# A change to a kernel

A Trainium2 kernel in raw Bass. Each change is traced through the code before it is run; then its result is given, and at the end why.

## The inputs

From the reference program:

~~~python
D_MODEL = 1024
BATCH = 1
SEQ = 256
DEPTH = 2
HEAD_DIM = 64
ROT_DIM = HEAD_DIM // 4
ROPE_THETA = 500000.0
Q_BLOCK = 128
NEG = -1e30
EPS = 1e-6
NSA_HEADS = 8
NSA_GROUPS = 2
NSA_REP = NSA_HEADS // NSA_GROUPS
CMP_LEN = 32
CMP_STRIDE = 16
CMP_HIDDEN = 256
SEL_LEN = 64
SEL_BLOCKS = 16
WINDOW = 512
DSA_HEADS = 8
IDX_HEADS = 8
IDX_DIM = 64
DSA_TOPK = 256
PEER_HEADS = 8
PEER_QDIM = 256
N_KEYS = 128
N_EXPERTS = N_KEYS * N_KEYS
PEER_HALF_TOPK = 16
PEER_TOPK = 16
PEER_TOKEN_BLOCK = 128
PLE_DIM = 256
MIX_A = NSA_HEADS * HEAD_DIM
MIX_B = DSA_HEADS * HEAD_DIM
IN_SIZES = (
    MIX_A,
    6 * NSA_GROUPS * HEAD_DIM,
    3 * NSA_HEADS,
    MIX_B,
    2 * HEAD_DIM,
    IDX_HEADS * IDX_DIM,
    IDX_DIM,
    IDX_HEADS,
    2 * D_MODEL,
)
IN_COLS = sum(IN_SIZES)
kernel_name = 'hybrid_nsa_dsa_peer_ple'
_drawn_inputs = setup_inputs
def setup_inputs(seed: int = 0) -> dict:
    key = jax.random.key(seed)
    ks = jax.random.split(key, 24)
    f32 = jnp.float32
    L = DEPTH
    def nrm(k, shape, scale):
        return jax.random.normal(k, shape, f32) * scale
    def gain(k, shape):
        return 1.0 + 0.05 * jax.random.normal(k, shape, f32)
    offset = jax.random.randint(ks[2], (BATCH, 1), 0, 1024, dtype=jnp.int32)
    positions = offset + jnp.arange(SEQ, dtype=jnp.int32)[None, :]
    return {
        'x': nrm(ks[0], (BATCH, SEQ, D_MODEL), 1.0),
        'p': nrm(ks[1], (DEPTH, BATCH, SEQ, PLE_DIM), 1.0),
        'positions': positions,
        'attn_norm': gain(ks[3], (L, D_MODEL)),
        'w_in': nrm(ks[4], (L, D_MODEL, IN_COLS), D_MODEL ** -0.5),
        'nsa_qk_gain': gain(ks[5], (L, 4, HEAD_DIM)),
        'cmp_pos': nrm(ks[6], (L, 2, CMP_LEN, HEAD_DIM), 0.1),
        'cmp_w1': nrm(ks[7], (L, 2, CMP_LEN * HEAD_DIM, CMP_HIDDEN), (CMP_LEN * HEAD_DIM) ** -0.5),
        'cmp_w2': nrm(ks[8], (L, 2, CMP_HIDDEN, HEAD_DIM), CMP_HIDDEN ** -0.5),
        'dsa_qk_gain': gain(ks[9], (L, 2, HEAD_DIM)),
        'w_branch_a': nrm(ks[10], (L, MIX_A, D_MODEL), MIX_A ** -0.5),
        'w_branch_b': nrm(ks[11], (L, MIX_B, D_MODEL), MIX_B ** -0.5),
        'w_out': nrm(ks[12], (L, D_MODEL, D_MODEL), 0.5 * D_MODEL ** -0.5),
        'ffn_norm': gain(ks[13], (L, D_MODEL)),
        'peer_wq': nrm(ks[14], (L, D_MODEL, PEER_HEADS * PEER_QDIM), D_MODEL ** -0.5),
        'peer_sub_keys': nrm(ks[15], (L, 2, N_KEYS, PEER_QDIM // 2), (PEER_QDIM // 2) ** -0.5),
        'peer_u': nrm(ks[16], (L, N_EXPERTS, D_MODEL), D_MODEL ** -0.5),
        'peer_v': nrm(ks[17], (L, N_EXPERTS, D_MODEL), PEER_HEADS ** -0.5),
        'ple_w': nrm(ks[18], (L, PLE_DIM, D_MODEL), PLE_DIM ** -0.5),
        'ple_gate_w': nrm(ks[19], (L, D_MODEL, D_MODEL), D_MODEL ** -0.5),
        'ple_norm': gain(ks[20], (L, D_MODEL)),
    }
def setup_inputs(seed=0):
    import zlib
    import numpy as np
    out = dict(_drawn_inputs(seed))
    spreads = {}
    factors = {'nsa_qk_gain': 3.166, 'dsa_qk_gain': 2.887}
    for name, (base, spread) in spreads.items():
        noise = np.random.default_rng([zlib.crc32(name.encode()), seed]).standard_normal(out[name].shape)
        drawn = base * np.exp(spread * noise) if base else spread * noise
        out[name] = jnp.asarray(drawn.astype(out[name].dtype))
    for name, factor in factors.items():
        out[name] = (out[name] * factor).astype(out[name].dtype)
    return out
~~~

## The kernel

This version passes the check below. Parts that the changes do not touch are left out, as marked.

~~~python
from contextlib import ExitStack
import concourse.bass as bass
from concourse import mybir
F32 = mybir.dt.float32
BF16 = mybir.dt.bfloat16
I32 = mybir.dt.int32
U32 = mybir.dt.uint32
ALU = mybir.AluOpType
ACT = mybir.ActivationFunctionType
AX = mybir.AxisListType
P = 128
DEPTH, SEQ, D = 2, 256, 1024
NT = SEQ // P
NK = D // P
HD = 64
HEADS = 8
ROT2 = HD // 8
EPS = 1e-6
NEG = -1e30
GONE = -3e38
SCALE = HD ** -0.5
CMP_STRIDE, CMP_LEN, NCMP = 16, 32, 15
CP = 16
TOPK_ROUNDS = 64 // 8
PICKS = 16
NKEYS = 128
PLE = 256
C_NQ, C_KS, C_KW, C_DQ, C_KB, C_IQ, C_IK = 0, 512, 640, 768, 1280, 1344, 1856
C_VS, C_VW, C_CK, C_CV, C_VB, C_NG, C_IW = 1920, 2048, 2176, 2304, 2432, 2496, 2520
ROW = 2528
ROPE_SLOTS, NORM_SLOTS = 30, 21
ROW_BLOCKS = [(b * 512, min(512, ROW - b * 512)) for b in range((ROW + 511) // 512)]
BLK = 1024
B_ROW = 0
B_GATE = B_ROW + 4 * len(ROW_BLOCKS)
B_W1 = B_GATE + 16
B_BR = B_W1 + 8
B_OUT = B_BR + 8
B_WQ = B_OUT + 8
B_EXP = B_WQ + 16
NCHUNK = 128
B_PLEW = B_EXP + 2 * NCHUNK
B_PLEG = B_PLEW + 2
RING = 4
PAIRS = -(-(B_PLEG + 8) // 2)
PAIRS += -PAIRS % RING
BODY = RING
Q_GA, Q_GF, Q_GAIN, Q_CGAIN = 0, 8, 16, 16 + NORM_SLOTS * HD
Q_POS = Q_CGAIN + HD
Q_W2 = Q_POS + 32
Q_SUB = Q_W2 + 4 * HD
Q_PT = Q_SUB + 2 * NKEYS
Q_PLEN = Q_PT + 2 * SEQ
NPARAM = Q_PLEN + D
T_NQ, T_DQ, T_IQ, T_KS, T_KW, T_KB, T_IK = 0, 4, 8, 12, 14, 16, 17
T_SRC = [c + 128 * j for c in (C_NQ, C_DQ, C_IQ) for j in range(4)]
ITEMS = [(b, t, hf) for b in range(3) for t in range(NT) for hf in range(2)]
def build(nc, x_in, stream, params, positions, inv_freq, out):
    ctx = ExitStack()
    with ctx:
        def sb(name, shape, dt=F32):
            return ctx.enter_context(nc.sbuf_tensor(name, shape, dt))
        layer_sems = []
        def sem(name, cleared=True):
            s = ctx.enter_context(nc.semaphore(name))
            if cleared:
                layer_sems.append(s)
            return s
        ps = ctx.enter_context(nc.psum_tensor("ps", [P, 8, 512], F32))
        x = sb("x", [P, NT, D])
        hT = sb("hT", [P, NK, SEQ])
        ring = sb("ring", [P, RING, 2, BLK])
        par = sb("par", [P, NPARAM])
        ident = sb("ident", [P, P])
        iota = sb("iota", [P, P])
        causal = sb("causal", [P, SEQ])
        cmask = sb("cmask", [P, NT, CP])
        cneg = sb("cneg", [P, NT, CP])
        headmask = sb("headmask", [P, HEADS])
        minus_half = sb("minus_half", [P, NT * NORM_SLOTS])
        zero16 = sb("zero16", [P, 512], BF16)
        cos = sb("cos", [P, NT + 1, ROT2])
        sin = sb("sin", [P, NT + 1, ROT2])
        small = sb("small", [P, 512])
        pickT = sb("pickT", [P, 3, SEQ])
        onehot1 = sb("onehot1", [P, 2, 4, P])
        onehot2 = sb("onehot2", [P, 2, 4, P])
        act = onehot1[:, 0, :, :].rearrange("p a b -> p (a b)").rearrange("p (b t) -> p b t", b=2)
        wgt = onehot1[:, 1, :, :].rearrange("p a b -> p (a b)").rearrange("p (b t) -> p b t", b=2)
        big = sb("big", [P, SEQ * NKEYS])
        G = big[:, :].rearrange("p (t i) -> p t i", t=SEQ)
        used = [0]
        def carve(n, *dims, **kw):
            a = big[:, used[0]:used[0] + n]
            used[0] += n
            assert used[0] <= SEQ * NKEYS
            return a.rearrange(*dims, **kw) if dims else a
        xn = carve(NT * D, "p (t d) -> p t d", t=NT)
        rows = carve(NT * ROW, "p (t c) -> p t c", t=NT)
        tmp = carve(NT * NORM_SLOTS * HD)
        qkT = carve(18 * SEQ, "p (s t) -> p s t", s=18)
        gateT = carve(16 * SEQ, "p (m t) -> p m t", m=16)
        Z = carve(2 * 16 * 2 * CP, "p (v j g n) -> p v j g n", v=2, j=16, g=2)
# ... lines 104 to 114 left out
        kdup = carve(NT * 6 * P, "p (t s c) -> p t s c", t=NT, s=6)
        used[0] = over
        sm = carve(2 * 4 * SEQ, "p (i h s) -> p i h s", i=2, h=4)
        prob = carve(2 * 4 * SEQ, "p (i h s) -> p i h s", i=2, h=4)
        probT = carve(2 * 2 * 512, "p (i b c) -> p i b c", i=2, b=2)
        pc = carve(NT * P, "p (t c) -> p t c", t=NT)
        y = carve(2 * NT * 512, "p (m t c) -> p m t c", m=2, t=NT)
        o_tmp = carve(512)
        peak_attention = used[0]
        used[0] = NT * D
        yT = carve(2 * 4 * SEQ, "p (m k t) -> p m k t", m=2, k=4)
        mergedT = carve(NK * SEQ, "p (k t) -> p k t", k=NK)
        gate_prod = carve(2 * SEQ)
        assert used[0] <= NT * D + NT * ROW + NT * NORM_SLOTS * HD
        used[0] = NT * D
        qPT = carve(16 * SEQ, "p (c t) -> p c t", c=16)
        keyscore = carve(NT * 16 * NKEYS, "p (t c n) -> p t c n", t=NT, c=16)
        keyrest = carve(NT * 16 * NKEYS, "p (t c n) -> p t c n", t=NT, c=16)
        top1 = carve(NT * 16 * PICKS, "p (t c k) -> p t c k", t=NT, c=16)
        idx1 = carve(NT * 16 * PICKS, "p (t c k) -> p t c k", t=NT, c=16)
# ... lines 135 to 141 left out
        expo = carve(NT * 128, "p (t h k) -> p t h k", t=NT, h=HEADS)
        used[0] = NT * D
        pw = carve(NT * D, "p (t d) -> p t d", t=NT)
        gate = carve(NT * D, "p (t d) -> p t d", t=NT)
        junk = carve(D)
        idx1u = idx1.bitcast(U32)
        pos2u = pos2.bitcast(U32)
        whichu = which.bitcast(U32)
        ss = small[:, 0:2]
        rstd = small[:, 2:4]
        psq = small[:, 4:6]
        prstd = small[:, 6:8]
        ms = small[:, 8:50].rearrange("p (t s) -> p t s", t=NT)
        msr = small[:, 50:92].rearrange("p (t s) -> p t s", t=NT)
# ... lines 156 to 170 left out
        def bank(b, lo=0, hi=512):
            return ps[:, b, lo:hi]
# ... lines 173 to 177 left out
        pair_full = [sem(f"pair_full{s}", False) for s in range(RING)]
        pair_free = sem("pair_free", False)
# ... lines 180 to 183 left out
        params_in = sem("params_in")
# ... lines 185 to 235 left out
        hot_ready = sem("hot_ready")
        g_ps = sem("g_ps")
        g_ready = sem("g_ready")
        act_ps = sem("act_ps")
        act_ready = sem("act_ready")
        wgt_ready = sem("wgt_ready")
        wgt_used = sem("wgt_used")
        pw_ps = sem("pw_ps")
        pw_ready = sem("pw_ready")
        pg_ps = sem("pg_ps")
        pg_ready = sem("pg_ready")
        ENGINES = 4
        block = ctx.enter_context(nc.Block())
        @block.sync
        def _(sp):
# ... lines 251 to 253 left out
            for s in range(RING):
                sp.dma_start(ring[:, s, :, :], stream[s]).then_inc(pair_full[s], 16)
            with sp.Fori(1, DEPTH * PAIRS // RING) as turn:
                for s in range(RING):
                    need = sp.snap(turn * RING + (s + 1 - RING))
                    src = sp.snap(turn * RING + s)
                    sp.wait_ge(pair_free, need)
                    sp.dma_start(ring[:, s, :, :],
                                 stream[bass.ds(src, 1)].rearrange("o p b c -> p (o b) c")).then_inc(pair_full[s], 16)
            sp.wait_ge(layer_go, DEPTH)
            sp.dma_start(out.rearrange("o (t p) d -> p (o t) d", p=P), x[:, :, :]).then_inc(out_dma, 16)
            sp.wait_ge(out_dma, 16)
        @block.gpsimd
        def _(g):
# ... lines 268 to 289 left out
            with g.Fori(0, DEPTH) as layer:
# ... lines 291 to 294 left out
                g.drain().then_inc(layer_done, 1)
                g.wait_ge(layer_done, layer * ENGINES + ENGINES)
                g.sem_inc(layer_over, 1)
                for s in layer_sems:
# ... lines 299 to 301 left out
        def _(a):
# ... lines 303 to 307 left out
            def norm_squares():
                for t in range(NT):
                    a.activation(junk, x[:, t, :], ACT.Square, accum_out=ss[:, t:t + 1])
                    a.drain()
                a.drain().then_inc(squares, 1)
            def norm_hT(m, b0, gain):
                for j in range(4):
                    a.wait_ge(xT_ps, 4 * m + j + 1)
                    for k in (2 * j, 2 * j + 1):
                        src = bank(b0 + j, (k % 2) * SEQ, (k % 2 + 1) * SEQ)
                        ins = a.activation(hT[:, k, :], src, ACT.Copy,
                                           scale=1.0 if gain is None else par[:, gain + k:gain + k + 1])
                    ins.then_inc(hT_ready, 1)
            with a.Fori(0, DEPTH) as layer:
                a.dma_start(par[:, :], params[bass.ds(layer, 1)].rearrange("o p c -> p (o c)")).then_inc(params_in, 16)
                norm_squares()
                a.wait_ge(params_in, 16)
                norm_hT(0, 4, Q_GA)
                for n, (c0, w) in enumerate([(c0, w) for c0, w in ROW_BLOCKS for t in range(NT)]):
                    a.wait_ge(row_ps, n + 1)
                    a.activation(rows[:, n % NT, c0:c0 + w], bank(n % 4, 0, w), ACT.Copy).then_inc(row_ready, 1)
                a.drain()
                for t in range(NT):
# ... lines 331 to 340 left out
                a.activation(hidT[:, :, :], bank(2, 0, 64).rearrange("p (f c) -> p f c", f=2),
                             ACT.Gelu_apprx_tanh).then_inc(hid_ready, 1)
                a.wait_ge(cmp_ps, 3)
                for half in range(2):
# ... lines 345 to 348 left out
                for n in range(9):
                    a.wait_ge(qk_ps, n + 1)
                    a.activation(qkT[:, 2 * n:2 * n + 2, :], bank(4 + n % 4).rearrange("p (s t) -> p s t", s=2),
                                 ACT.Copy).then_inc(qk_ready, 1)
                for t in range(NT):
                    keys = (t + 1) * P
# ... lines 355 to 366 left out
                a.activation(relu[:, 0:1, :], bank(6, 0, 256).rearrange("p (h s) -> p h s", h=1),
                             ACT.Copy).then_inc(pcT_ready, 1)
                def exps(i):
                    _, t, _ = ITEMS[i]
                    a.wait_ge(sm_ready, i + 1)
                    if i >= 2:
                        a.wait_ge(pT_ps, i - 1)
                    for h in range(4):
                        ins = a.activation(prob[:, i % 2, h, 0:(t + 1) * P], sm[:, i % 2, h, 0:(t + 1) * P], ACT.Exp,
                                           scale=SCALE, bias=nmax[:, i, h:h + 1], accum_out=sums[:, i, h:h + 1])
                    a.drain().then_inc(prob_ready, 1)
                def copies(i):
                    _, t, _ = ITEMS[i]
                    a.wait_ge(pT_ps, i + 1)
                    if i >= 2:
                        a.wait_ge(o_ps, i - 1)
                    for b in range(t + 1):
                        ins = a.activation(probT[:, i % 2, b, :], bank(4 + b), ACT.Copy)
                    ins.then_inc(pT_ready, 1)
# ... lines 386 to 390 left out
                for n in range(4):
                    a.wait_ge(yT_ps, n + 1)
                    a.activation(yT[:, n // 2, 2 * (n % 2):2 * (n % 2) + 2, :],
                                 bank(n).rearrange("p (k t) -> p k t", k=2), ACT.Copy).then_inc(yT_ready, 1)
                a.wait_ge(xn_ready, 2)
                norm_squares()
                norm_hT(1, 4, Q_GF)
                for n in range(8):
                    a.wait_ge(q_ps, n + 1)
                    a.activation(qPT[:, 2 * n:2 * n + 2, :], bank(n % 2).rearrange("p (c t) -> p c t", c=2),
                                 ACT.Copy).then_inc(q_ready, 1)
                    if n % 2:
                        for t in range(NT):
                            a.wait_ge(ks_ps, (n // 2) * 2 + t + 1)
                            a.activation(keyscore[:, t, 2 * n - 2:2 * n + 2, :],
                                         bank(2 + t).rearrange("p (c n) -> p c n", c=4), ACT.Copy).then_inc(ks_ready, 1)
                a.wait_ge(gexp_in, 1)
                a.activation(expo[:, :, :, :], expo[:, :, :, :], ACT.Exp).then_inc(gexp_out, 1)
                a.wait_ge(pickT_ps, 1)
                a.activation(pickT[:, 0:2, :], bank(6).rearrange("p (v t) -> p v t", v=2), ACT.Copy).then_inc(pickT_ready, 1)
                a.activation(pickT[:, 2, :], bank(7, 0, SEQ), ACT.Copy).then_inc(pickT_ready, 1)
                a.sem_inc(g_ready, 2)
                with a.Fori(0, SEQ // 8) as i:
                    for b in range(2):
                        a.wait_ge(g_ps, i * 2 + (b + 3))
                        a.activation(big[:, bass.ds(i * (8 * P) + b * 4 * P, 4 * P)], bank(4 + b),
                                     ACT.Copy).then_inc(g_ready, 1)
                with a.Fori(0, NCHUNK // 2) as i:
                    for b in range(2):
                        a.wait_ge(act_ps, i * 2 + (b + 1))
                        a.wait_ge(wgt_ready, i * 2 + (b + 1))
                        a.activation(act[:, b, :], bank(4 + b, 0, SEQ), ACT.Gelu_apprx_tanh).then_inc(act_ready, 1)
                a.wait_ge(pw_ps, 1)
                for n in range(4):
                    a.activation(pw[:, n // 2, (n % 2) * 512:(n % 2) * 512 + 512], bank(4 + n), ACT.Copy)
                a.drain()
                for t in range(NT):
                    a.activation(junk, pw[:, t, :], ACT.Square, accum_out=psq[:, t:t + 1])
                    a.drain()
                a.drain().then_inc(pw_ready, 1)
# ... lines 431 to 437 left out
                a.drain().then_inc(layer_done, 1)
                a.wait_ge(layer_go, layer + 1)
        @block.vector
        def _(v):
# ... lines 442 to 470 left out
            v.wait_ge(consts_pool, 1)
            def rsqrt_mean(step, src, n):
                v.tensor_scalar(rms_steps[step], src, 1.0 / n, EPS, ALU.mult, ALU.add).then_inc(rms_in, 1)
                v.wait_ge(rms_out, step + 1)
            def norm_x(m):
                v.wait_ge(squares, m + 1)
                rsqrt_mean((0, 3, 5)[m], ss[:, :], D)
                for t in range(NT):
                    ins = v.tensor_scalar(xn[:, t, :], x[:, t, :], rstd[:, t:t + 1], None, ALU.mult)
                ins.then_inc(xn_ready, 1)
            def rope(lo, hi, c, s, shape):
# ... lines 482 to 495 left out
                v.drain()
                v.tensor_tensor(lo, parts[0], parts[1], ALU.subtract)
                return v.tensor_tensor(hi, parts[2], parts[3], ALU.add)
            with v.Fori(0, DEPTH) as layer:
                norm_x(0)
                v.wait_ge(row_ready, 2 * len(ROW_BLOCKS))
                v.wait_ge(params_in, 16)
                nrows = rows[:, :, 0:NORM_SLOTS * HD]
                nslots = nrows.rearrange("p t (s d) -> p t s d", d=HD)
                tslots = tmp.rearrange("p (t s d) -> p t s d", t=NT, d=HD)
# ... lines 506 to 676 left out
                    v.tensor_tensor(xs, bank(n), xs, ALU.add)
                v.drain().then_inc(xn_ready, 1)
                norm_x(1)
                v.wait_ge(ks_ready, 8)
                both = [(t, c) for t in range(NT) for c in range(16)]
                for t, c in both:
                    v.max(top1[:, t, c, 0:8], keyscore[:, t, c, :])
# ... lines 684 to 750 left out
                with v.Fori(0, SEQ // 8) as i:
                    for b in range(2):
                        v.wait_ge(g_ps, i * 2 + (b + 1))
                        for j in range(4):
                            tok = bass.ds(i * 8 + (4 * b + j), 1)
                            v.tensor_scalar(onehot1[:, b, j, :], iota[:, :], pickT[:, 0, tok], None, ALU.is_equal)
                            ins = v.tensor_scalar(onehot2[:, b, j, :], iota[:, :], pickT[:, 1, tok], pickT[:, 2, tok],
                                                  ALU.is_equal, ALU.mult)
                        ins.then_inc(hot_ready, 1)
                v.wait_ge(g_ready, SEQ // 4 + 2)
                v.sem_inc(wgt_ready, 2)
                with v.Fori(0, NCHUNK // 2) as i:
                    for b in range(2):
                        v.wait_ge(act_ready, i * 2 + (b + 1))
                        v.wait_ge(wgt_used, i * 2 + (b + 1))
                        v.tensor_tensor(wgt[:, b, :], act[:, b, :], G[:, :, bass.ds(i * 2 + b, 1)].squeeze(2),
                                        ALU.mult).then_inc(wgt_ready, 1)
                v.wait_ge(wgt_used, NCHUNK + 2)
                for n in range(4):
                    xs = x[:, n // 2, (n % 2) * 512:(n % 2) * 512 + 512]
                    v.tensor_tensor(xs, bank(n), xs, ALU.add)
                v.drain().then_inc(xn_ready, 1)
                v.wait_ge(pw_ready, 1)
                rsqrt_mean(4, psq[:, :], D)
                norm_x(2)
                for t in range(NT):
                    v.scalar_tensor_tensor(pw[:, t, :], pw[:, t, :], prstd[:, t:t + 1], par[:, Q_PLEN:Q_PLEN + D],
                                           ALU.mult, ALU.mult)
                v.drain()
                v.wait_ge(pg_ready, 4)
                for t in range(NT):
                    v.tensor_tensor(pw[:, t, :], pw[:, t, :], gate[:, t, :], ALU.mult)
                v.drain()
                for t in range(NT):
                    v.tensor_tensor(x[:, t, :], x[:, t, :], pw[:, t, :], ALU.add)
                v.drain().then_inc(layer_done, 1)
                v.wait_ge(layer_go, layer + 1)
        @block.tensor
        def _(pe):
            pe.wait_ge(consts_pool, 1)
            pe.wait_ge(consts_dve, 1)
            with pe.Fori(0, DEPTH) as layer:
                turns = PAIRS // RING * 16
                def block_of(n):
                    return ring[:, (n // 2) % RING, n % 2, :]
                def arrive(n):
                    if n % 2 == 0:
                        p = n // 2
                        pe.wait_ge(pair_full[p % RING], layer * turns + 16 * (p // RING + 1))
                owed = [0]
                def settle(ins):
                    if owed[0]:
                        ins.then_inc(pair_free, owed[0])
                        owed[0] = 0
                def norm_T(m, b0):
                    pe.wait_ge(xn_ready, [1, 3, 5][m])
                    for j in range(4):
                        for k in (2 * j, 2 * j + 1):
                            for t in range(NT):
                                ins = pe.transpose(bank(b0 + j, (k % 2) * SEQ + t * P, (k % 2) * SEQ + t * P + P),
                                                   xn[:, t, k * P:(k + 1) * P], ident[:, :])
                                settle(ins)
                        ins.then_inc(xT_ps, 1)
                    pe.wait_ge(hT_ready, 4 * (m + 1))
                norm_T(0, 4)
                for cb, (c0, w) in enumerate(ROW_BLOCKS):
                    for t in range(NT):
# ... lines 818 to 820 left out
                        for k in range(NK):
# ... lines 822 to 828 left out
                            if t == NT - 1 and k == 3:
                                ins.then_inc(pair_free, 1)
                        owed[0] += t == NT - 1
                        ins.then_inc(row_ps, 1)
# ... lines 833 to 854 left out
                def transposes(n):
                    if n >= 4:
                        pe.wait_ge(qk_ready, n - 3)
                    for s in (2 * n, 2 * n + 1):
                        for t in range(NT):
                            src = rows[:, t, T_SRC[s]:T_SRC[s] + P] if s < T_KS else kdup[:, t, s - T_KS, :]
                            ins = pe.transpose(bank(4 + n % 4, (s % 2) * SEQ + t * P, (s % 2) * SEQ + t * P + P),
                                               src, ident[:, :])
                            settle(ins)
                    ins.then_inc(qk_ps, 1)
                pe.wait_ge(mg_ready, 8)
                pe.wait_ge(z_ready, 1)
                for kv in range(2):
                    for b in range(4):
                        blk = B_W1 + 4 * kv + b
                        arrive(blk)
                    for half in range(2):
                        for j in range(16):
                            wv = block_of(B_W1 + 4 * kv + j // 4).rearrange("p (j c) -> p j c", j=4)
                            ins = pe.matmul(bank(2 + kv, half * 32, half * 32 + 32),
                                            wv[:, j % 4, half * P:(half + 1) * P],
                                            Z[:, kv, j, :, :].rearrange("p g n -> p (g n)"),
                                            start=(j == 0), stop=(j == 15))
                            settle(ins)
                            if half == 1 and j == 7:
                                ins.then_inc(pair_free, 1)
                    owed[0] += 1
                    ins.then_inc(cmp_ps, 1)
# ... lines 883 to 895 left out
                def side(h):
                    return (h % 2) * HD
# ... lines 898 to 923 left out
                for t in range(NT):
                    pe.matmul(bank(t), relu[:, 0, t * P:(t + 1) * P], vcblk[:, :, :].rearrange("p h d -> p (h d)"),
                              start=True, stop=True).then_inc(oc_ps, 1)
                pe.wait_ge(y_added, 1)
                def scores(i):
# ... lines 929 to 941 left out
                def prob_T(i):
                    _, t, _ = ITEMS[i]
                    pe.wait_ge(prob_ready, i + 1)
                    if i >= 1:
                        pe.wait_ge(pT_ready, i)
                    for b in range(t + 1):
                        for j in range(4):
                            ins = pe.transpose(bank(4 + b, j * P, (j + 1) * P), prob[:, i % 2, j, b * P:(b + 1) * P],
                                               ident[:, :])
                    ins.then_inc(pT_ps, 1)
                def outputs(i):
                    b, t, hf = ITEMS[i]
                    pe.wait_ge(pT_ready, i + 1)
                    if i >= 2:
                        pe.wait_ge(y_added, i)
                    for j in range(4):
                        col = (C_VS + (4 * hf + j) // 4 * HD, C_VW + (4 * hf + j) // 4 * HD, C_VB)[b]
                        for kb in range(t + 1):
                            ins = pe.matmul(bank(6 + i % 2, j * HD, (j + 1) * HD),
                                            probT[:, i % 2, kb, j * P:(j + 1) * P], rows[:, kb, col:col + HD],
                                            start=(kb == 0), stop=(kb == t))
                    ins.then_inc(o_ps, 1)
# ... lines 964 to 981 left out
                for m in range(NK):
# ... lines 983 to 995 left out
                    owed[0] += m % 2
                def streamed(blk, b0, left, nk):
                    for k in range(nk):
                        arrive(blk + k)
                        for n in range(4):
                            t = n // 2
                            ins = pe.matmul(bank(b0 + n), left[:, k, t * P:(t + 1) * P],
                                            block_of(blk + k)[:, (n % 2) * 512:(n % 2) * 512 + 512],
                                            start=(k == 0), stop=(k == nk - 1))
                            settle(ins)
                        if k % 2 and k < nk - 1:
                            ins.then_inc(pair_free, 1)
                    owed[0] += 1
                    return ins
                pe.wait_ge(br_ready, NK)
                streamed(B_OUT, 0, mergedT, NK).then_inc(wo_ps, 1)
                norm_T(1, 4)
                sub = par[:, Q_SUB:Q_SUB + 2 * NKEYS].rearrange("p (s n) -> p s n", s=2)
# ... lines 1014 to 1045 left out
                with pe.Fori(0, SEQ // 8) as i:
                    for b in range(2):
                        pe.wait_ge(hot_ready, i * 2 + (b + 1))
                        pe.wait_ge(g_ready, i * 2 + (b + 1))
                        for j in range(4):
                            ins = pe.matmul(bank(4 + b, j * P, (j + 1) * P), onehot2[:, b, j, :], onehot1[:, b, j, :],
                                            start=True, stop=True)
                        ins.then_inc(g_ps, 1)
                for n in range(4):
                    pe.matmul(bank(n), zero16[:, 0:P], zero16[:, :], start=True, stop=False, skip_group_check=True)
                pe.wait_ge(g_ready, SEQ // 4 + 2)
                pe.sem_inc(wgt_used, 2)
                arrive(B_EXP)
                for c in range(2):
                    wv = block_of(B_EXP + c).rearrange("p (k c) -> p k c", k=NK)
                    for k in range(NK):
                        ins = pe.matmul(bank(4 + c, 0, SEQ), wv[:, k, :], hT[:, k, :],
                                        start=(k == 0), stop=(k == NK - 1))
                    ins.then_inc(act_ps, 1)
                def chunk(j, i, first_pair, with_act):
                    slot = (first_pair + j) % RING
                    step = (first_pair + j) // RING
                    c = i * BODY + j
                    pe.wait_ge(pair_full[slot], layer * turns + (i * 16 + 16 * (step + 1)))
                    pe.wait_ge(wgt_ready, c + 3)
                    for n in range(4):
                        t = n // 2
                        ins = pe.matmul(bank(n), wgt[:, j % 2, t * P:(t + 1) * P],
                                        ring[:, slot, 0, (n % 2) * 512:(n % 2) * 512 + 512],
                                        start=False, stop=False, skip_group_check=True)
                        if n == 0:
                            ins.then_inc(pair_free, 1)
                    ins.then_inc(wgt_used, 1)
                    if with_act:
                        wv = ring[:, slot, 1, :].rearrange("p (k c) -> p k c", k=NK)
                        for k in range(NK):
                            ins = pe.matmul(bank(4 + j % 2, 0, SEQ), wv[:, k, :], hT[:, k, :],
                                            start=(k == 0), stop=(k == NK - 1))
                        ins.then_inc(act_ps, 1)
                first_pair = B_EXP // 2 + 1
                with pe.Fori(0, NCHUNK // BODY - 1) as i:
                    for j in range(BODY):
                        chunk(j, i, first_pair, True)
                last = NCHUNK // BODY - 1
                for j in range(BODY - 2):
                    chunk(j, last, first_pair, True)
                p = B_EXP // 2 + NCHUNK - 1
                pe.wait_ge(pair_full[p % RING], layer * turns + 16 * (p // RING + 1))
                for b in range(2):
                    pe.wait_ge(wgt_ready, NCHUNK - 2 + b + 3)
                    for n in range(4):
                        t = n // 2
                        ins = pe.matmul(bank(n), wgt[:, b, t * P:(t + 1) * P],
                                        ring[:, p % RING, b, (n % 2) * 512:(n % 2) * 512 + 512],
                                        start=False, stop=(b == 1), skip_group_check=True)
                        if b == 0 and n == 0:
                            ins.then_inc(pair_free, 1)
                    ins.then_inc(wgt_used, 1)
                owed[0] += 1
                streamed(B_PLEW, 4, par[:, Q_PT:Q_PT + 2 * SEQ].rearrange("p (k t) -> p k t", k=2), 2).then_inc(pw_ps, 1)
                norm_T(2, 0)
                pe.wait_ge(pw_ready, 1)
                streamed(B_PLEG, 4, hT, NK).then_inc(pg_ps, 1)
                for p in range((B_PLEG + 8) // 2, PAIRS):
                    pe.wait_ge(pair_full[p % RING], layer * turns + 16 * (p // RING + 1))
                    owed[0] += 1
                pe.drain().then_inc(pair_free, owed[0])
                pe.drain().then_inc(layer_done, 1)
                pe.wait_ge(layer_go, layer + 1)
def _stream(i):
    import numpy as np
# ... lines 1117 to 1127 left out
        def columns(w):
            return w.reshape(NK, P, -1, P).transpose(2, 1, 0, 3).reshape(-1, P, BLK)
# ... lines 1130 to 1147 left out
    par = np.zeros((DEPTH, P, NPARAM), np.float32)
# ... lines 1149 to 1162 left out
def kernel(**inputs):
# ... lines 1164 to 1177 left out
        "in_positions": posl,
        "in_inv_freq": np.ascontiguousarray(np.broadcast_to(inv, (P, ROT2))),
    }
    nc = bacc.Bacc("TRN2", target_bir_lowering=False, num_devices=1)
    args = [nc.dram_tensor(n, a.shape, mybir.dt.from_np(a.dtype), kind="ExternalInput").ap() for n, a in arrays.items()]
    o = nc.dram_tensor("out_0", (1, SEQ, D), F32, kind="ExternalOutput").ap()
    build(nc, *args, o)
    r = run(nc, [arrays], core_ids=[0])
    return r.results[0]["out_0"]
~~~

## The check

Each version is built for the chip and then run in the instruction-level simulator with its race detector on. The run must end, and the outputs must be finite and agree with the reference within bounds. A version can fail by a data race, a semaphore race, a deadlock, NaN or inf, wrong values, a read of memory that it has not written, or a refusal by the build. The simulator fills memory that was never written with NaN and refuses most reads of bytes that still belong to an earlier tile. The race detector takes semaphore waits and drains, with what follows from them, as order. Queue order serves between TensorE's matmuls and transposes, except in the row-tile case below; on another engine it does not order a compute instruction's write after an earlier compute instruction's read, whatever the distance. It also counts as data races, when nothing orders them, two engines on one PSUM bank and 32-partition quadrant, reads included; two matmuls from different row tiles of one tiling mode into one bank and quadrant; and two Pool instructions in which different Q7 cores both read or both write the same 16 partitions, the cores being counted from each operand's start partition. A wait on an engine's compute instruction covers its earlier compute instructions. Most reads of SBUF or PSUM bytes last written under another tensor's name are refused, padding included.

## Change 1, to the kernel above

~~~diff
--- before.py
+++ after.py
@@ -2,6 +2,7 @@
 import concourse.bass as bass
 from concourse import mybir
 F32 = mybir.dt.float32
+F32R = mybir.dt.float32r
 BF16 = mybir.dt.bfloat16
 I32 = mybir.dt.int32
 U32 = mybir.dt.uint32
@@ -41,15 +42,16 @@
 NCHUNK = 128
 B_PLEW = B_EXP + 2 * NCHUNK
 B_PLEG = B_PLEW + 2
-RING = 4
+RING = 2
 PAIRS = -(-(B_PLEG + 8) // 2)
 PAIRS += -PAIRS % RING
-BODY = RING
+BODY = 2
 Q_GA, Q_GF, Q_GAIN, Q_CGAIN = 0, 8, 16, 16 + NORM_SLOTS * HD
 Q_POS = Q_CGAIN + HD
 Q_W2 = Q_POS + 32
 Q_SUB = Q_W2 + 4 * HD
-Q_PT = Q_SUB + 2 * NKEYS
+Q_END = Q_SUB + 2 * NKEYS
+Q_PT = Q_END
 Q_PLEN = Q_PT + 2 * SEQ
 NPARAM = Q_PLEN + D
 T_NQ, T_DQ, T_IQ, T_KS, T_KW, T_KB, T_IK = 0, 4, 8, 12, 14, 16, 17
@@ -69,8 +71,11 @@
         ps = ctx.enter_context(nc.psum_tensor("ps", [P, 8, 512], F32))
         x = sb("x", [P, NT, D])
         hT = sb("hT", [P, NK, SEQ])
+        hs = sb("hs", [P, 2, NK * SEQ], F32R)
+        split = sb("split", [P, 2, 2, 2, BLK], F32R)
+        wgt = sb("wgt", [P, 2, 2, SEQ], F32R)
         ring = sb("ring", [P, RING, 2, BLK])
-        par = sb("par", [P, NPARAM])
+        pT = sb("pT", [P, 2 * SEQ])
         ident = sb("ident", [P, P])
         iota = sb("iota", [P, P])
         causal = sb("causal", [P, SEQ])
@@ -83,10 +88,10 @@
         sin = sb("sin", [P, NT + 1, ROT2])
         small = sb("small", [P, 512])
         pickT = sb("pickT", [P, 3, SEQ])
-        onehot1 = sb("onehot1", [P, 2, 4, P])
-        onehot2 = sb("onehot2", [P, 2, 4, P])
-        act = onehot1[:, 0, :, :].rearrange("p a b -> p (a b)").rearrange("p (b t) -> p b t", b=2)
-        wgt = onehot1[:, 1, :, :].rearrange("p a b -> p (a b)").rearrange("p (b t) -> p b t", b=2)
+        rest = hT[:, :, :].rearrange("p k t -> p (k t)")
+        onehot1 = rest[:, 0:1024].rearrange("p (b j i) -> p b j i", b=2, j=4)
+        onehot2 = rest[:, 1024:2048].rearrange("p (b j i) -> p b j i", b=2, j=4)
+        act = rest[:, 0:2 * SEQ].rearrange("p (b t) -> p b t", b=2)
         big = sb("big", [P, SEQ * NKEYS])
         G = big[:, :].rearrange("p (t i) -> p t i", t=SEQ)
         used = [0]
@@ -96,6 +101,7 @@
             assert used[0] <= SEQ * NKEYS
             return a.rearrange(*dims, **kw) if dims else a
         xn = carve(NT * D, "p (t d) -> p t d", t=NT)
+        par = carve(Q_END)
         rows = carve(NT * ROW, "p (t c) -> p t c", t=NT)
         tmp = carve(NT * NORM_SLOTS * HD)
         qkT = carve(18 * SEQ, "p (s t) -> p s t", s=18)
@@ -118,15 +124,14 @@
         prob = carve(2 * 4 * SEQ, "p (i h s) -> p i h s", i=2, h=4)
         probT = carve(2 * 2 * 512, "p (i b c) -> p i b c", i=2, b=2)
         pc = carve(NT * P, "p (t c) -> p t c", t=NT)
-        y = carve(2 * NT * 512, "p (m t c) -> p m t c", m=2, t=NT)
+        y = big[:, 0:NT * D].rearrange("p (m t c) -> p m t c", m=2, t=NT)
         o_tmp = carve(512)
-        peak_attention = used[0]
-        used[0] = NT * D
+        used[0] = NT * D + Q_END
         yT = carve(2 * 4 * SEQ, "p (m k t) -> p m k t", m=2, k=4)
         mergedT = carve(NK * SEQ, "p (k t) -> p k t", k=NK)
         gate_prod = carve(2 * SEQ)
-        assert used[0] <= NT * D + NT * ROW + NT * NORM_SLOTS * HD
-        used[0] = NT * D
+        assert used[0] <= NT * D + Q_END + NT * ROW + NT * NORM_SLOTS * HD
+        used[0] = NT * D + Q_END
         qPT = carve(16 * SEQ, "p (c t) -> p c t", c=16)
         keyscore = carve(NT * 16 * NKEYS, "p (t c n) -> p t c n", t=NT, c=16)
         keyrest = carve(NT * 16 * NKEYS, "p (t c n) -> p t c n", t=NT, c=16)
@@ -143,7 +148,8 @@
         used[0] = NT * D
         pw = carve(NT * D, "p (t d) -> p t d", t=NT)
         gate = carve(NT * D, "p (t d) -> p t d", t=NT)
-        junk = carve(D)
+        plen = carve(D)
+        junk = big[:, SEQ * NKEYS - D:SEQ * NKEYS]
         idx1u = idx1.bitcast(U32)
         pos2u = pos2.bitcast(U32)
         whichu = which.bitcast(U32)
@@ -236,6 +242,10 @@
         hot_ready = sem("hot_ready")
         g_ps = sem("g_ps")
         g_ready = sem("g_ready")
+        hs_ready = sem("hs_ready")
+        hi_ready = sem("hi_ready")
+        lo_ready = sem("lo_ready")
+        plen_in = sem("plen_in")
         act_ps = sem("act_ps")
         act_ready = sem("act_ready")
         wgt_ready = sem("wgt_ready")
@@ -319,9 +329,11 @@
                                            scale=1.0 if gain is None else par[:, gain + k:gain + k + 1])
                     ins.then_inc(hT_ready, 1)
             with a.Fori(0, DEPTH) as layer:
-                a.dma_start(par[:, :], params[bass.ds(layer, 1)].rearrange("o p c -> p (o c)")).then_inc(params_in, 16)
+                mine = params[bass.ds(layer, 1)].rearrange("o p c -> p (o c)")
+                a.dma_start(par, mine[:, 0:Q_END]).then_inc(params_in, 16)
+                a.dma_start(pT[:, :], mine[:, Q_PT:Q_PLEN]).then_inc(params_in, 16)
                 norm_squares()
-                a.wait_ge(params_in, 16)
+                a.wait_ge(params_in, 32)
                 norm_hT(0, 4, Q_GA)
                 for n, (c0, w) in enumerate([(c0, w) for c0, w in ROW_BLOCKS for t in range(NT)]):
                     a.wait_ge(row_ps, n + 1)
@@ -395,6 +407,8 @@
                 a.wait_ge(xn_ready, 2)
                 norm_squares()
                 norm_hT(1, 4, Q_GF)
+                a.drain()
+                a.activation(hs[:, 0, :], hT[:, :, :].rearrange("p k t -> p (k t)"), ACT.Copy).then_inc(hs_ready, 1)
                 for n in range(8):
                     a.wait_ge(q_ps, n + 1)
                     a.activation(qPT[:, 2 * n:2 * n + 2, :], bank(n % 2).rearrange("p (c t) -> p c t", c=2),
@@ -415,12 +429,33 @@
                         a.wait_ge(g_ps, i * 2 + (b + 3))
                         a.activation(big[:, bass.ds(i * (8 * P) + b * 4 * P, 4 * P)], bank(4 + b),
                                      ACT.Copy).then_inc(g_ready, 1)
-                with a.Fori(0, NCHUNK // 2) as i:
-                    for b in range(2):
-                        a.wait_ge(act_ps, i * 2 + (b + 1))
-                        a.wait_ge(wgt_ready, i * 2 + (b + 1))
-                        a.activation(act[:, b, :], bank(4 + b, 0, SEQ), ACT.Gelu_apprx_tanh).then_inc(act_ready, 1)
+                first_pair = B_EXP // 2
+                turns = PAIRS // RING * 16
+                def round_block(slot, blk):
+                    a.activation(split[:, slot, blk, 0, :], ring[:, slot, blk, :], ACT.Copy).then_inc(hi_ready, 1)
+                def gelu(j, acts, weights):
+                    a.wait_ge(act_ps, acts)
+                    a.wait_ge(wgt_ready, weights)
+                    a.activation(act[:, j % 2, :], bank(4 + j % 2, 0, SEQ), ACT.Gelu_apprx_tanh).then_inc(act_ready, 1)
+                a.wait_ge(pair_full[first_pair % RING], layer * turns + 16 * (first_pair // RING + 1))
+                for c in range(2):
+                    round_block(first_pair % RING, c)
+                with a.Fori(0, NCHUNK // BODY - 1) as i:
+                    for j in range(BODY):
+                        slot, step = (first_pair + 1 + j) % RING, (first_pair + 1 + j) // RING
+                        a.wait_ge(pair_full[slot], layer * turns + (i * 16 + 16 * (step + 1)))
+                        a.wait_ge(wgt_used, i * BODY + (j + 2))
+                        round_block(slot, 0)
+                        gelu(j, i * BODY + (j + 1), i * BODY + (j + 1))
+                        round_block(slot, 1)
+                last_pair = first_pair + NCHUNK - 1
+                a.wait_ge(pair_full[last_pair % RING], layer * turns + 16 * (last_pair // RING + 1))
+                a.wait_ge(wgt_used, NCHUNK)
+                for j in range(BODY):
+                    round_block(last_pair % RING, j)
+                    gelu(j, NCHUNK - 1 + j, NCHUNK - 1 + j)
                 a.wait_ge(pw_ps, 1)
+                a.dma_start(plen, mine[:, Q_PLEN:NPARAM]).then_inc(plen_in, 16)
                 for n in range(4):
                     a.activation(pw[:, n // 2, (n % 2) * 512:(n % 2) * 512 + 512], bank(4 + n), ACT.Copy)
                 a.drain()
@@ -499,7 +534,7 @@
             with v.Fori(0, DEPTH) as layer:
                 norm_x(0)
                 v.wait_ge(row_ready, 2 * len(ROW_BLOCKS))
-                v.wait_ge(params_in, 16)
+                v.wait_ge(params_in, 32)
                 nrows = rows[:, :, 0:NORM_SLOTS * HD]
                 nslots = nrows.rearrange("p t (s d) -> p t s d", d=HD)
                 tslots = tmp.rearrange("p (t s d) -> p t s d", t=NT, d=HD)
@@ -677,6 +712,9 @@
                     v.tensor_tensor(xs, bank(n), xs, ALU.add)
                 v.drain().then_inc(xn_ready, 1)
                 norm_x(1)
+                v.wait_ge(hs_ready, 1)
+                v.tensor_tensor(hs[:, 1, :], hT[:, :, :].rearrange("p k t -> p (k t)"), hs[:, 0, :].bitcast(F32),
+                                ALU.subtract).then_inc(hs_ready, 1)
                 v.wait_ge(ks_ready, 8)
                 both = [(t, c) for t in range(NT) for c in range(16)]
                 for t, c in both:
@@ -759,13 +797,36 @@
                         ins.then_inc(hot_ready, 1)
                 v.wait_ge(g_ready, SEQ // 4 + 2)
                 v.sem_inc(wgt_ready, 2)
-                with v.Fori(0, NCHUNK // 2) as i:
-                    for b in range(2):
-                        v.wait_ge(act_ready, i * 2 + (b + 1))
-                        v.wait_ge(wgt_used, i * 2 + (b + 1))
-                        v.tensor_tensor(wgt[:, b, :], act[:, b, :], G[:, :, bass.ds(i * 2 + b, 1)].squeeze(2),
-                                        ALU.mult).then_inc(wgt_ready, 1)
-                v.wait_ge(wgt_used, NCHUNK + 2)
+                first_pair = B_EXP // 2
+                def rest_of(slot, block):
+                    return v.tensor_tensor(split[:, slot, block, 1, :], ring[:, slot, block, :],
+                                           split[:, slot, block, 0, :].bitcast(F32), ALU.subtract)
+                def weights(j, chunk, acts, used):
+                    v.wait_ge(act_ready, acts)
+                    v.tensor_tensor(act[:, j % 2, :], act[:, j % 2, :], G[:, :, chunk].squeeze(2), ALU.mult)
+                    v.drain()
+                    v.wait_ge(wgt_used, used)
+                    v.tensor_copy(wgt[:, j % 2, 0, :], act[:, j % 2, :])
+                    v.drain()
+                    v.tensor_tensor(wgt[:, j % 2, 1, :], act[:, j % 2, :], wgt[:, j % 2, 0, :].bitcast(F32),
+                                    ALU.subtract).then_inc(wgt_ready, 1)
+                v.wait_ge(hi_ready, 2)
+                rest_of(first_pair % RING, 0)
+                rest_of(first_pair % RING, 1).then_inc(pair_free, 1)
+                with v.Fori(0, NCHUNK // BODY - 1) as i:
+                    for j in range(BODY):
+                        slot = (first_pair + 1 + j) % RING
+                        v.wait_ge(hi_ready, i * (2 * BODY) + (2 * j + 3))
+                        rest_of(slot, 0).then_inc(lo_ready, 1)
+                        weights(j, bass.ds(i * BODY + j, 1), i * BODY + (j + 1), i * BODY + (j + 2))
+                        v.wait_ge(hi_ready, i * (2 * BODY) + (2 * j + 4))
+                        rest_of(slot, 1).then_inc(pair_free, 1)
+                for j in range(BODY):
+                    c = NCHUNK - BODY + j
+                    v.wait_ge(hi_ready, NCHUNK * 2 - 1 + j)
+                    rest_of((first_pair + NCHUNK - 1) % RING, j).then_inc((lo_ready, pair_free)[j], 1)
+                    weights(j, bass.ds(c, 1), c + 1, c + 2)
+                v.wait_ge(wgt_used, NCHUNK + 3)
                 for n in range(4):
                     xs = x[:, n // 2, (n % 2) * 512:(n % 2) * 512 + 512]
                     v.tensor_tensor(xs, bank(n), xs, ALU.add)
@@ -773,8 +834,9 @@
                 v.wait_ge(pw_ready, 1)
                 rsqrt_mean(4, psq[:, :], D)
                 norm_x(2)
-                for t in range(NT):
-                    v.scalar_tensor_tensor(pw[:, t, :], pw[:, t, :], prstd[:, t:t + 1], par[:, Q_PLEN:Q_PLEN + D],
+                v.wait_ge(plen_in, 16)
+                for t in range(NT):
+                    v.scalar_tensor_tensor(pw[:, t, :], pw[:, t, :], prstd[:, t:t + 1], plen,
                                            ALU.mult, ALU.mult)
                 v.drain()
                 v.wait_ge(pg_ready, 4)
@@ -1054,55 +1116,45 @@
                 for n in range(4):
                     pe.matmul(bank(n), zero16[:, 0:P], zero16[:, :], start=True, stop=False, skip_group_check=True)
                 pe.wait_ge(g_ready, SEQ // 4 + 2)
-                pe.sem_inc(wgt_used, 2)
-                arrive(B_EXP)
-                for c in range(2):
-                    wv = block_of(B_EXP + c).rearrange("p (k c) -> p k c", k=NK)
+                pe.sem_inc(wgt_used, 3)
+                first_pair = B_EXP // 2
+                pe.wait_ge(hs_ready, 2)
+                PASSES = ((0, 0), (0, 1), (1, 0))
+                def pre_act(b, slot, block):
                     for k in range(NK):
-                        ins = pe.matmul(bank(4 + c, 0, SEQ), wv[:, k, :], hT[:, k, :],
-                                        start=(k == 0), stop=(k == NK - 1))
-                    ins.then_inc(act_ps, 1)
-                def chunk(j, i, first_pair, with_act):
-                    slot = (first_pair + j) % RING
-                    step = (first_pair + j) // RING
-                    c = i * BODY + j
-                    pe.wait_ge(pair_full[slot], layer * turns + (i * 16 + 16 * (step + 1)))
-                    pe.wait_ge(wgt_ready, c + 3)
+                        for n, (s_, m) in enumerate(PASSES):
+                            ins = pe.matmul(bank(4 + b, 0, SEQ), split[:, slot, block, s_, k * P:(k + 1) * P],
+                                            hs[:, m, k * SEQ:(k + 1) * SEQ], start=(k == 0 and n == 0),
+                                            stop=(k == NK - 1 and n == 2))
+                    return ins
+                def product(b, slot, block, last=False):
                     for n in range(4):
                         t = n // 2
-                        ins = pe.matmul(bank(n), wgt[:, j % 2, t * P:(t + 1) * P],
-                                        ring[:, slot, 0, (n % 2) * 512:(n % 2) * 512 + 512],
-                                        start=False, stop=False, skip_group_check=True)
-                        if n == 0:
-                            ins.then_inc(pair_free, 1)
-                    ins.then_inc(wgt_used, 1)
-                    if with_act:
-                        wv = ring[:, slot, 1, :].rearrange("p (k c) -> p k c", k=NK)
-                        for k in range(NK):
-                            ins = pe.matmul(bank(4 + j % 2, 0, SEQ), wv[:, k, :], hT[:, k, :],
-                                            start=(k == 0), stop=(k == NK - 1))
-                        ins.then_inc(act_ps, 1)
-                first_pair = B_EXP // 2 + 1
+                        for s_, m in PASSES:
+                            ins = pe.matmul(bank(n), wgt[:, b, s_, t * P:(t + 1) * P],
+                                            split[:, slot, block, m, (n % 2) * 512:(n % 2) * 512 + 512],
+                                            start=False, stop=last and s_ == 1, skip_group_check=True)
+                    return ins
+                pe.wait_ge(pair_free, layer * PAIRS + (first_pair + 1))
+                for c in range(2):
+                    pre_act(c, first_pair % RING, c).then_inc(act_ps, 1)
+                def chunk(i, j):
+                    slot = (first_pair + 1 + j) % RING
+                    pe.wait_ge(lo_ready, i * BODY + (j + 1))
+                    pe.wait_ge(wgt_ready, i * BODY + (j + 3))
+                    product(j % 2, slot, 0).then_inc(wgt_used, 1)
+                    pe.wait_ge(pair_free, layer * PAIRS + (i * BODY + (first_pair + j + 2)))
+                    return slot
                 with pe.Fori(0, NCHUNK // BODY - 1) as i:
                     for j in range(BODY):
-                        chunk(j, i, first_pair, True)
-                last = NCHUNK // BODY - 1
-                for j in range(BODY - 2):
-                    chunk(j, last, first_pair, True)
-                p = B_EXP // 2 + NCHUNK - 1
-                pe.wait_ge(pair_full[p % RING], layer * turns + 16 * (p // RING + 1))
-                for b in range(2):
-                    pe.wait_ge(wgt_ready, NCHUNK - 2 + b + 3)
-                    for n in range(4):
-                        t = n // 2
-                        ins = pe.matmul(bank(n), wgt[:, b, t * P:(t + 1) * P],
-                                        ring[:, p % RING, b, (n % 2) * 512:(n % 2) * 512 + 512],
-                                        start=False, stop=(b == 1), skip_group_check=True)
-                        if b == 0 and n == 0:
-                            ins.then_inc(pair_free, 1)
-                    ins.then_inc(wgt_used, 1)
-                owed[0] += 1
-                streamed(B_PLEW, 4, par[:, Q_PT:Q_PT + 2 * SEQ].rearrange("p (k t) -> p k t", k=2), 2).then_inc(pw_ps, 1)
+                        pre_act(j % 2, chunk(i, j), 1).then_inc(act_ps, 1)
+                pe.wait_ge(lo_ready, NCHUNK - 1)
+                pe.wait_ge(wgt_ready, NCHUNK + 1)
+                product(0, (first_pair + NCHUNK - 1) % RING, 0).then_inc(wgt_used, 1)
+                pe.wait_ge(pair_free, layer * PAIRS + (first_pair + NCHUNK))
+                pe.wait_ge(wgt_ready, NCHUNK + 2)
+                product(1, (first_pair + NCHUNK - 1) % RING, 1, True).then_inc(wgt_used, 1)
+                streamed(B_PLEW, 4, pT[:, :].rearrange("p (k t) -> p k t", k=2), 2).then_inc(pw_ps, 1)
                 norm_T(2, 0)
                 pe.wait_ge(pw_ready, 1)
                 streamed(B_PLEG, 4, hT, NK).then_inc(pg_ps, 1)
@@ -1178,7 +1230,7 @@
         "in_positions": posl,
         "in_inv_freq": np.ascontiguousarray(np.broadcast_to(inv, (P, ROT2))),
     }
-    nc = bacc.Bacc("TRN2", target_bir_lowering=False, num_devices=1)
+    nc = bacc.Bacc("TRN2", target_bir_lowering=False, num_devices=1, dynamic_dma_scratch_size=256)
     args = [nc.dram_tensor(n, a.shape, mybir.dt.from_np(a.dtype), kind="ExternalInput").ap() for n, a in arrays.items()]
     o = nc.dram_tensor("out_0", (1, SEQ, D), F32, kind="ExternalOutput").ap()
     build(nc, *args, o)
~~~

### Trace

1. The hunks, in order.
   - The `F32R` name is added.
   - `RING` goes 4→2, which sets the ring slots, `pair_full`, SP's prefetch distance and `turns`. `BODY` goes 4→2.
   - `Q_END` splits the parameters.
   - New SBUF: `hs`, `split`, `wgt` (F32R) and `pT`. `par` moves into `big`. The one-hots and `act` move onto `hT`.
   - `y` moves to `big[:, 0:NT*D]`, `junk` to the end of `big`, and `plen` is carved after `gate`.
   - Four semaphores: `hs_ready`, `hi_ready`, `lo_ready`, `plen_in`.
   - ACT: two parameter DMAs, `hs[:, 0]`, rounded expert blocks, the `plen` DMA.
   - DVE: `hs[:, 1]`, remainders into `split`, split weights, and `pair_free` increments for the expert pairs.
   - PE: three-pass matmuls on banks 0-5, new waits, `pair_free` no longer raised in the chunk loop.
   - The DMA scratch size becomes 256.

2. Constants. There are 5 row blocks, so `B_GATE`=20, `B_W1`=36, `B_BR`=44, `B_OUT`=52, `B_WQ`=60, `B_EXP`=76, `B_PLEW`=332, `B_PLEG`=334, ending at 342. `PAIRS` is 171, padded to 172 for either ring size. `turns` becomes 172/2*16 = 1376. The pair layout of the stream is unchanged.

3. Space, per partition. `big` 131072, `x` 8192, `hT` 8192, `hs` 16384, `split` 32768, `wgt` 4096, `ring` 16384 and `pT` 2048 make 219136. `ident`, `iota`, `causal`, `small`, `pickT` and `zero16` add 512+512+1024+2048+3072+1024 = 8192. The masks, `minus_half`, `cos` and `sin` add 648. The sum is 227976. The Trainium skill's SBUF page gives 224 KiB active, 229376 bytes; less 256 if the new argument is the scratch per partition, 1144 remain. Nothing printed exceeds the space.

4. SP with two slots. Slot `s` on trip `turn` loads pair `2*turn+s` after `need = turn*2 + (s-1)`, so pair p waits for `pair_free >= p-1`: pairs 0..p-2 must all be released. At most two pairs are resident. Every consumer that waits for two pairs at once must therefore have released everything earlier *before* those waits. Does each do so?

5. `streamed` takes `arrive(blk + k)` one block at a time. For its first pair p the previous pair p-1 may still be owed, but p needs only p-2. The owed release goes on the first matmul through `settle(ins)`, before pair p+1 is awaited. At odd k the pair is released on the last of the four matmuls. That consumer works with two slots.

6. The compression section waits differently: `for b in range(4): blk = B_W1 + 4 * kv + b; arrive(blk)` awaits all four blocks, two pairs, before any matmul. For kv=0 the blocks are 36..39, pairs 18 and 19. Pair 19 needs `pair_free >= 18`, so the last gate pair, 17, must already be released. Whether it is depends on left-out lines 833-854; no guess is made.

7. Suppose kv=0 proceeds. At `half == 1 and j == 7`, `ins.then_inc(pair_free, 1)` releases pair 18, bringing the count to 19 if all earlier pairs are released. Pair 19 is last read at half=1, j=15. After it stands only `owed[0] += 1` and `ins.then_inc(cmp_ps, 1)`. The owed count is a Python integer; no instruction carries it yet.

8. kv=1: blocks 40..43, pairs 20 and 21.
   - `arrive(40)`: pair 20, slot 0, needs `pair_free >= 19`. That is met, and the load goes out.
   - `arrive(42)`: pair 21, slot 1; PE waits `pair_full[1] >= 16*(21//2+1)` = 176. SP's trip turn=10, s=1 has `need` = 20 before issuing that load.
   - Count 20 requires pair 19's release. It sits in `owed[0]` and is attached by `settle(ins)` only to the first matmul of kv=1, which follows the `arrive` in PE's program.
   
   So PE waits for pair 21, SP waits for pair 19's release, and that release follows PE's wait. Can anything else raise `pair_free`? DVE's new increments come only in the expert loop, far later. PE's own earlier increments total at most 19 unless a pair were released twice, and no printed line does that. Nothing between the two kv trips is left out.

9. The same trip with the old ring: pair 21 needed `pair_free >= 18`, which is pairs 0..17. Pair 19's debt could stay open. The new value of `RING` is what removes the slack, on every schedule and in layer 0.

10. The remaining places, briefly. Expert counts: `first_pair`=38, slot 0; trip i=0, j=0 takes pair 39 in slot 1, `step`=19, full value 320; j=1 takes pair 40 in slot 0, value 336. The last loop trip, i=62, ends at pair 164, and the tail takes 165. DVE raises `pair_free` 1+126+1 = 128 times for pairs 38..165, so the total agrees.

11. Expert order: ACT overwrites `split[slot]` only after `wgt_used >= i*2+j+2`. With the seed of 3, i=0, j=1 needs 3, already met, and would overwrite slot 0 (pair 38), still read by `pre_act` for its initial chunks. Does something later order it? ACT's `gelu` at j=0 waits `act_ps >= 1`, covering only chunk 0's read. The write `round_block(0, 0)` at j=1 touches block 0 alone, which only chunk 0 read; block 1 follows `gelu(1, 2, ...)`, which waits for `act_ps >= 2`. Both reads are covered. DVE's remainder writes follow through `hi_ready`.

12. Aliases. `act` on `hT` is written after `act_ps`, which PE raises after its one-hot matmuls, and pre-activations read `hs`, not `hT`. `hs[:, 0]` is followed by `hs_ready`, DVE subtracts, and PE waits `hs_ready >= 2`. `plen` is loaded after `pw_ps`, by which time every weight product has read G, and DVE waits `plen_in`. No earlier failure shows here.

13. Operands: F32R tiles feed both sides of the new matmuls, outputs go to fp32 PSUM in runs of at most 512 columns, and DVE reads SBUF only. `last and s_ == 1` stops on the third pass, (1,0). These look legal; the Trainium skill does not say how a builder treats F32R groups mixed with the BF16 zeroing matmul.

14. Weighing. The wait cycle of step 8 is met in the first layer's compression stage, before any expert code runs, and rests wholly on printed lines. A stop at the gate pair (step 6) would be the same kind. A refusal by the build over F32R could come sooner, and nothing printed points to it. The forecast is a hang between PE and SP on the stream ring.

Verdict before the run: it deadlocks (chance of passing: 6 in 100).

### Result

The version deadlocked.

~~~text
DeadlockException: Deadlock detected!
simulate(): machine quiescent with 57 timeline(s) still parked — deadlock:
  core 0 I-119: parked on SemWait { wait: SyncWait { sync_type: semaphore, id: 114, ant_name: Some("rms_in"), wait_mode: sem_ge_imm, wait_value: Some(3), wait_reg: None }, receive_overhead_ns: 35 }
  core 0 I-2050: parked on SemWait { wait: SyncWait { sync_type: semaphore, id: 106, ant_name: Some("pair_full1"), wait_mode: sem_ge_reg, wait_value: None, wait_reg: Some("PE_tmp_2046") }, receive_overhead_ns: 29 }
[cut]
~~~

## Trying a fix

Step 8 found this. The `pair_full1` wait in I-2050 fits PE's wait for pair 21; its register value is not shown. I-119, parked at `rms_in` 3, likely waits for a later norm. Deferring each second-pair `arrive` to `j == 8` lets `settle` release first, covering step 6 too.

~~~diff
--- before.py
+++ after.py
@@ -928,9 +928,8 @@
                 pe.wait_ge(z_ready, 1)
                 for kv in range(2):
-                    for b in range(4):
-                        blk = B_W1 + 4 * kv + b
-                        arrive(blk)
                     for half in range(2):
                         for j in range(16):
+                            if half == 0 and j % 4 == 0:
+                                arrive(B_W1 + 4 * kv + j // 4)
                             wv = block_of(B_W1 + 4 * kv + j // 4).rearrange("p (j c) -> p j c", j=4)
                             ins = pe.matmul(bank(2 + kv, half * 32, half * 32 + 32),
~~~

Pair 20 needs count 19, which the release of pair 18 supplies. The first kv=1 matmul then settles pair 19, so pair 21's need of 20 is met before `j == 8`. Increment totals and space stay unchanged. The main risk is a hidden fault: a debt for pair 37 in left-out lines, or the expert section's F32R groups and races, none of which has run yet. Passing is somewhat more likely than not. Chance of passing: 64 in 100.

The patched version passed the check.

The pass confirms that waiting inside the loop breaks the cycle of step 8, and no second fault showed in the simulator; the patched version was not run on a chip. The patch cures the fault. SP's prefetch order and the two-slot ring stay as the change set them, so nothing of the change is given up. "covering step 6 too" rests on left-out lines: the message does not show which `kv` trip stopped.

## Why change 1 failed

The deciding rule is the code's own semaphore arithmetic: with `RING = 2` SP loads pair p only once `pair_free >= p-1`, so no wait for p may stand ahead of the instruction that carries the release of p-2. An owed release goes out only on a later matmul or transpose that is given to `settle`, or on the drain at the end of the layer. `RING = 4` asked for p-3 and left that debt room. The same waits would hang on a chip, where the version was not run.

The trace in hindsight. Step 8 decided it, with the rule of step 4 and the old count of step 9; all three recount. Step 5 is false in part: "At odd k the pair is released on the last of the four matmuls" holds only for `k < nk - 1`; the last pair is owed. That does not touch the result.

Step 6 rested on left-out lines, and the message does not tell kv=0 from kv=1. The build did not refuse, which settles step 13's doubt about F32R and step 3's about space. The pass of the patched version supports steps 10 to 12 in the simulator.

To carry over. When a ring of slots shrinks, take each wait for a load, and first those of a consumer that waits for several loads at once. Check that every release the loader needs for that load can happen without the wait being passed: it is carried by an instruction ahead of the wait, or by another engine that does not depend on the wait.
